# A change to a kernel

A Trainium2 kernel in raw Bass. Each change is traced through the code before it is run; then its result is given, and at the end why.

## The inputs

From the reference program:

~~~python
D_MODEL = 1024
BATCH = 1
SEQ = 1024
DEPTH = 2
GRID_W = 64
CTX_LEN = 256
N_MIXERS = 2
D_RNN = 1024
RG_HEADS = 8
RG_BLOCK = D_RNN // RG_HEADS
RG_CONV = 4
RG_C = 8.0
POOL_WINDOWS = (2, 4, 8, 16)
N_POOL_GROUPS = len(POOL_WINDOWS)
POOL_GROUP = D_MODEL // N_POOL_GROUPS
D_FF = 3 * D_MODEL
FFN_CONV = 3
N_MOD = 6
N_RG_LAYERS = (DEPTH + 1) // 2
N_POOL_LAYERS = DEPTH // 2
EPS = 1e-6
kernel_name = "hybrid_rglru_pool_dit_trunk"
_drawn_inputs = setup_inputs
def setup_inputs(seed: int = 0) -> dict:
    key = jax.random.key(seed)
    ks = iter(jax.random.split(key, 32))
    f32 = jnp.float32
    def nrm(shape, scale):
        return jax.random.normal(next(ks), shape, f32) * scale
    a0 = jax.random.uniform(next(ks), (N_RG_LAYERS, 2, D_RNN), f32, 0.9, 0.999)
    return {
        "x": nrm((BATCH, SEQ, D_MODEL), 1.0),
        "c": nrm((BATCH, D_MODEL), 1.0),
        "ctx": nrm((BATCH, CTX_LEN, D_MODEL), 1.0),
        "c_ctx": nrm((D_MODEL,), 1.0),
        "ada_w": nrm((DEPTH, D_MODEL, N_MOD * D_MODEL), 0.5 * D_MODEL ** -0.5),
        "ada_b": nrm((DEPTH, N_MOD * D_MODEL), 0.01),
        "norm_pre_mix": 1.0 + nrm((DEPTH, D_MODEL), 0.05),
        "norm_post_mix": 1.0 + nrm((DEPTH, D_MODEL), 0.05),
        "norm_pre_ffn": 1.0 + nrm((DEPTH, D_MODEL), 0.05),
        "norm_post_ffn": 1.0 + nrm((DEPTH, D_MODEL), 0.05),
        "rg_w_in": nrm((N_RG_LAYERS, D_MODEL, 2 * D_RNN), D_MODEL ** -0.5),
        "rg_conv_w": nrm((N_RG_LAYERS, RG_CONV, D_RNN), RG_CONV ** -0.5),
        "rg_conv_b": nrm((N_RG_LAYERS, D_RNN), 0.01),
        "rg_gate_a_w": nrm((N_RG_LAYERS, 2, RG_HEADS, RG_BLOCK, RG_BLOCK), RG_BLOCK ** -0.5),
        "rg_gate_a_b": nrm((N_RG_LAYERS, 2, D_RNN), 0.01),
        "rg_gate_x_w": nrm((N_RG_LAYERS, 2, RG_HEADS, RG_BLOCK, RG_BLOCK), RG_BLOCK ** -0.5),
        "rg_gate_x_b": nrm((N_RG_LAYERS, 2, D_RNN), 0.01),
        "rg_lambda": jnp.log(a0) - jnp.log1p(-a0),
        "rg_w_out": nrm((N_RG_LAYERS, D_RNN, D_MODEL), D_RNN ** -0.5),
        "pool_w": nrm((N_POOL_LAYERS, N_POOL_GROUPS, POOL_GROUP, POOL_GROUP), POOL_GROUP ** -0.5),
        "pool_b": nrm((N_POOL_LAYERS, D_MODEL), 0.01),
        "pool_scale": 1.0 + nrm((N_POOL_LAYERS, D_MODEL), 0.1),
        "ffn_w_up": nrm((DEPTH, D_MODEL, 2 * D_FF), D_MODEL ** -0.5),
        "ffn_conv_w": nrm((DEPTH, FFN_CONV, D_FF), FFN_CONV ** -0.5),
        "ffn_conv_b": nrm((DEPTH, D_FF), 0.01),
        "ffn_w_down": nrm((DEPTH, D_FF, D_MODEL), D_FF ** -0.5),
    }
def setup_inputs(seed=0):
    import zlib
    import numpy as np
    out = dict(_drawn_inputs(seed))
    spreads = {}
    factors = {'ctx': 4.244,
     'norm_post_mix': 2.679,
     'norm_post_ffn': 2.917,
     'rg_conv_b': 6.093,
     'rg_gate_a_b': 39.289,
     'rg_gate_x_b': 23.543,
     'pool_b': 8.0,
     'ffn_conv_b': 8.0}
    for name, (base, spread) in spreads.items():
        noise = np.random.default_rng([zlib.crc32(name.encode()), seed]).standard_normal(out[name].shape)
        drawn = base * np.exp(spread * noise) if base else spread * noise
        out[name] = __import__('jax').numpy.asarray(drawn.astype(out[name].dtype))
    for name, factor in factors.items():
        out[name] = (out[name] * factor).astype(out[name].dtype)
    return out
~~~

## The kernel

This version passes the check below. Parts that the changes do not touch are left out, as marked.

~~~python
from contextlib import ExitStack
import concourse.bass as bass
from concourse import mybir
P = 128
D = 1024
T = 1024
NC_ = 256
KT = D // P
HF = 512
NH = 8
FJ = 3 * D // P
GW = 64
GR = T // GW
WINDOWS = (2, 4, 8, 16)
# ... lines 15 to 26 left out
BAND_AT = [0]
for _w in WINDOWS:
    BAND_AT.append(BAND_AT[-1] + (_w + 1) * GW)
# ... lines 30 to 38 left out
def build_trunk(nc, xT, ctxT, params, ada, wA, wB, wC, gatew, poolw, poolcnt, ident_in, outT):
    with ExitStack() as top:
        def sb(name, shape, dt=F32, scope=top):
            return scope.enter_context(nc.sbuf_tensor(name, shape, dt))
        def sem(name):
            return top.enter_context(nc.semaphore(name))
        def overlay(*plan):
            with ExitStack() as scope:
                out = []
                for n, item in enumerate(plan):
# ... lines 49 to 70 left out
        ident = sb("ident", [P, P])
# ... lines 72 to 111 left out
        OPS = {"11": (W_hi["A"], W_lo["A"], 0), "12": (W_hi["A"], W_lo["A"], HF),
# ... lines 113 to 128 left out
        def ready_at(name, t, first=False):
# ... lines 130 to 142 left out
        OUT = {"11": 2, "12": 3, "S4": 6, "S1": 7, "S2": 2, "S3": 3, "22": 2}
        ZT_hi, ZT_lo = overlay(("ZT_hi", [P, KT, T], F32R), ("ZT_lo", [P, KT, T], F32R))
        band, cnt1, edge = overlay(96, ("band", [P, BAND_AT[-1]], F32R), ("cnt1", [P, T]),
                                   ("edge", [P, len(WINDOWS), 2, GW]))
        pool_w, spare = overlay(128 + 1 / 128, ("pool_w", [P, 2, D]), ("spare", [P, 2 * D], F32R))
        cc, cnt_row = overlay(145 + 1 / 128, ("cc", [P, 3, len(WINDOWS) * KT]), ("cnt_row", [P, P]))
        cnt3, = overlay(120 + 1 / 128, ("cnt3", [P, T]))
        cnt = (raw["C"][:], cnt1[:], Ub[:, 0:T], cnt3[:])
        ps = top.enter_context(nc.psum_tensor("ps", [P, 8, 512], F32))
# ... lines 152 to 176 left out
        acc_done, acc_copied = sem("acc_done"), sem("acc_copied")
        ssq_done, rms_made = ([sem(f"{n}{h}") for h in range(2)] for n in ("ssq_done", "rms_made"))
        rstd_made, rb_done = ([sem(f"{n}{h}") for h in range(2)] for n in ("rstd_made", "rb_done"))
        csq_made, cssq_done, crms_made = sem("ctx_sq_made"), sem("ctx_ssq_done"), sem("ctx_rms_made")
        crstd_made, cdiag_made, crb_done = sem("ctx_rstd_made"), sem("ctx_diag_made"), sem("ctx_rb_done")
        cscaled, caffine, chi, hc_ready = sem("ctx_scaled"), sem("ctx_affine"), sem("ctx_hi"), sem("ctx_h_ready")
        x_scaled, affine_made, h_hi = sem("x_scaled"), sem("affine_made"), sem("h_hi")
        h_ready = (sem("h_ready_even"), sem("h_ready_odd"))
        gated_dve, gated_pool = sem("gated_ready_dve"), sem("gated_ready_pool")
        extra_full, extra_hi, extra_ready, out0_done = sem("extra_full"), sem("extra_hi"), sem("extra_ready"), sem("out0_done")
        y_scaled, y_evac = sem("y_scaled"), sem("y_evac")
        x_new = (sem("x_new_even"), sem("x_new_odd"))
        rec_evac, conv_step, u_made = sem("rec_evac"), sem("conv_step"), sem("u_made")
        g_made, tanh_made, exp_made, sqrt_made = sem("g_made"), sem("tanh_made"), sem("exp_made"), sem("sqrt_made")
        mult_made, iu_made, b_made = sem("mult_made"), sem("iu_made"), sem("b_made")
        iu_last = sem("iu_last")
        scan_ctx, scan_done, ysum_made, gy_made = sem("scan_ctx"), sem("scan_done"), sem("ysum_made"), sem("gy_made")
        u_evac, tap_done, conv_a, conv_done = sem("u_evac"), sem("tap_done"), sem("conv_a"), sem("conv_done")
        gelu_done, f_mul, f_hi, f_ready = sem("gelu_done"), sem("f_mul"), sem("f_hi"), sem("f_ready")
        d_done, d_added, d_copied = sem("d_done"), sem("d_added"), sem("d_copied")
        tile_affine, band_step, band_ready = sem("tile_affine"), sem("band_step"), sem("band_ready")
        cols_full, cols_made = sem("cnt_cols_full"), sem("cnt_cols_made")
        cols_step, cols_ready = sem("cnt_cols_step"), sem("cnt_cols_ready")
        z_done, zt_hi, zt_lo = sem("z_done"), sem("zt_hi"), sem("zt_lo")
        cdiag_step, pool_evac, pool_biased = sem("cnt_diag_made"), sem("pool_evac"), sem("pool_biased")
        last_mul, last_hi, last_ready = sem("last_f_mul"), sem("last_f_hi"), sem("last_f_ready")
        cnt_full = [sem(f"cnt_full{g}") for g in range(4)]
        poolw_full, pool_mm, out_done = sem("poolw_full"), sem("pool_mm"), sem("out_done")
        block = top.enter_context(nc.Block())
        def col(name, n=0, w=1):
            c = _COLS[name] + n
            return par[:, bass.ds(c, w)]
        def flat(banks):
            return banks.rearrange("p a b -> p (a b)")
        def hs(h):
            return slice(h * HF, h * HF + HF)
        H_BASE = {0: 0, 1: 16, 2: 32, 4: 48}
        GATED = [(h, k) for h in range(2) for k in range(KT - 1)] + [(0, KT - 1), (1, KT - 1)]
        LO_POOL = [(0, 0), (0, 1), (1, 0), (1, 1), (1, 2)]
        LO_DVE = [(0, k) for k in range(2, KT)] + [(1, k) for k in range(3, KT)]
        def gated_at(h, k):
            return H_BASE[1] + GATED.index((h, k)) + 1
# ... lines 219 to 224 stand in the diff
        def form(q, h):
            if (q, h) == (4, 0):
                return "acc"
            if q == 1 or q and q % 2 == 0:
                return "chain"
            return "late" if q in (3, 7) and h else "tree"
        def adds_to(q, h, chain, pairs, tree=0):
            each = {"chain": chain, "tree": pairs + tree, "late": pairs, "acc": 0}
            return sum(each[form(n, h)] for n in range(q))
        def chain_end(q, h):
            if (q, h) == (1, 1):
                return KT - 1
            if (q, h) == (6, 0):
                return KT - 3
            return KT - 2 if h and q % 2 == 0 else KT
        def evens_to(q, h):
            each = {"tree": 3, "late": 2, "acc": 0}
            return sum(chain_end(n, h) - 1 if form(n, h) == "chain" else each[form(n, h)] for n in range(q))
        def odds_to(q, h):
            return adds_to(q, h, 0, 2)
        def both_to(q, h):
            return trees_to(q, h)
        def trees_to(q, h):
            return sum(form(n, h) == "tree" for n in range(q))
        def square_slot(q, h, p):
            if q in (1, 2):
                return (sq1, sq2)[q - 1][:, p], 0
            if q in (4, 6) and h == 0:
                return (sq4[:, p % 4] if q == 4 else sq6[:, p]), 0
            if q % 2 == 0 and q:
                return (acc + tuple(S))[p % 4], p // 4 * HF
            return acc[p] if p < 2 else S[p % 2], h * HF
        def square_cols(q, h, p):
            src, at = square_slot(q, h, p)
            return src[:, at:at + HF]
        def ssq_bank(q, h):
            return 2 if q in (3, 7) else 6 + h if q == 4 else 4 + h
        def rb_bank(q, h):
            return 3 if q in (3, 7) and h == 0 else 6 + h
        def wait_h(eng, fill, h, k):
            eng.wait_ge(h_ready[k % 2], 8 * (fill // 2) + 4 * h + k // 2 + 1)
        def wait_new(eng, i, h, m):
            eng.wait_ge(x_new[m % 2], 8 * i + 4 * h + m // 2 + 1)
        @block.sync
        def _(sp_):
# ... lines 270 to 296 left out
            sp_.dma_start(ident[:], ident_in).then_inc(const_full, 16)
# ... lines 298 to 345 left out
            sp_.dma_start(cnt_row[0:4 * KT], poolcnt.rearrange("g (i p) -> (g i) p", p=P)).then_inc(cols_full, 16)
# ... lines 347 to 414 left out
            for g in (1, 2, 3, 0):
                if g == 3:
                    sp_.wait_ge(d_done, 8 * FJ)
                sp_.dma_start(cnt[g], poolcnt[g:g + 1, :].to_broadcast([P, T])).then_inc(cnt_full[g], 16)
# ... lines 419 to 428 left out
        def _(pe):
            def product(s, w_cols, pieces, first=True, last=True):
                for w, part in ((W_hi[s], 0), (W_hi[s], 1), (W_lo[s], 0)):
                    for out, hi, lo in pieces:
                        mm = pe.matmul(out, w[:, w_cols:w_cols + P], (hi, lo)[part],
                                       start=first and w is W_hi[s] and part == 0,
                                       stop=last and w is W_lo[s])
                return mm
            def piece(banks, hi, lo, k, h):
                return banks[:, h], hi[:, k, hs(h)], lo[:, k, hs(h)]
            def ada_direct(out):
                pe.wait_ge(e_full, 32)
                pe.wait_ge(e1_full, 32)
                for i, tile in enumerate((E, E_first)):
                    for k in range(KT):
                        mm = pe.matmul(out[:, i:i + 1], tile[:, k], silu_c[:, k, 0:1], start=k == 0, stop=k == KT - 1)
                mm.then_inc(ada_out, 1)
            def unit(s, n, banks):
                pe.wait_ge(w_ready[s], n + 1)
                for k in range(KT):
                    mm = product(s, k * P, [piece(banks, H_hi, H_lo, k, h) for h in range(2)], k == 0, k == KT - 1)
                mm.then_inc(unit_done[s], 1)
            def first_units(fill, units, h, context=None):
                for s, n, banks in units:
                    pe.wait_ge(w_ready[s], n + 1)
                    for k in range(KT):
                        wait_h(pe, fill, h, k)
                        pieces = [piece(banks, H_hi, H_lo, k, h)]
                        if context is not None and h == 1 and s == "A":
                            pe.wait_ge(hc_ready, 1)
                            pieces.append((context, Hc_hi[:, k], Hc_lo[:, k]))
                        mm = product(s, k * P, pieces, k == 0, k == KT - 1)
                    if h == 1:
                        mm.then_inc(unit_done[s], 1)
            def ada_columns(n_red, n, out):
                pe.wait_ge(red_made, n_red)
                for i in range(n):
                    mm = pe.matmul(out[:, i:i + 1], red[:, i], ones[:, 0:1], start=True, stop=True)
                mm.then_inc(ada_out, 1)
            def column_sums(q, h, src, at, first, last):
                for t in range(4):
                    mm = pe.matmul(ps[:, ssq_bank(q, h), 4 * h + t:4 * h + t + 1], src[:, at + t * P:at + t * P + P],
                                   ones[:, 0:1], start=first and t == 0, stop=last and t == 3)
                if last:
                    mm.then_inc(ssq_done[h], 1)
# ... lines 474 to 500 left out
            def add_squares(q, h, ps_):
                for p in ps_:
                    pe.wait_ge(sq_made[h], 8 * q + p + 1)
                    pe.matmul(ps[:, 5], ident[:], square_cols(q, h, p), start=p == 0, stop=p == KT - 1)\
                        .then_inc(acc_done, 1)
            def spread(q, h):
                pe.wait_ge(rstd_made[h], q + 1)
                for t in range(4):
                    mm = pe.matmul(ps[:, rb_bank(q, h), t * P:t * P + P],
                                   rstd[:, 4 * h + t:4 * h + t + 1].to_broadcast([P, P]), ident[:],
                                   start=True, stop=True)
                mm.then_inc(rb_done[h], 1)
# ... lines 513 to 517 left out
            for t in range(2):
                for k in range(KT):
                    mm = pe.matmul(ps[:, 0, t:t + 1], ctx_sq[:, k, t * P:(t + 1) * P], ones[:, 0:1],
                                   start=k == 0, stop=k == KT - 1)
            mm.then_inc(cssq_done, 1)
# ... lines 523 to 532 left out
            for q in (1, 3):
                pe.wait_ge(part_step, 8 * (q + 1))
                for n in range(4):
                    for v in range(2):
                        c = 2 * (4 * q + n) + v
                        mm = pe.matmul(ps[:, 2, c:c + 1], ada_part[:, v, 4 * (q // 2) + n], ones[:, 0:1],
                                       start=True, stop=True)
            mm.then_inc(ada_out, 1)
            norm(0, 0)
            norm(0, 1)
            def head(hd, last=False):
# ... lines 544 to 550 left out
                for gi in range(4):
# ... lines 552 to 558 left out
                    for out, src in ((ps[:, b, 0:NC_], u[:, 0:NC_]), (ps[:, b + 1], u[:, LAT:LAT + HF]),
                                     (ps[:, b + 2], u[:, LAT + HF:TA])):
                        mm = pe.matmul(out, gw[:, gi], src, start=True, stop=True)
                    mm.then_inc(gate_done, 1)
                if not last:
# ... lines 564 to 566 left out
                    for k in range(KT):
                        pieces = [piece(ps[:, 1:3, :], H_hi, H_lo, k, h) for h in range(2)]
                        pieces.append((ps[:, 0, 0:NC_], Hc_hi[:, k], Hc_lo[:, k]))
                        mm = product(s, k * P, pieces, k == 0, k == KT - 1)
                    mm.then_inc(unit_done[s], 1)
# ... lines 572 to 583 left out
            for m in range(KT):
# ... lines 585 to 592 left out
                for k in range(KT - 1):
                    if m == 0:
                        wait_gated(0, k)
                    mm = product(s, k * P, [piece(ps[:, m:m + 1], H_hi, H_lo, k, 0)], k == 0, False)
                mm.then_inc(unit_done[s], 1)
# ... lines 598 to 602 left out
            for m in range(KT):
# ... lines 604 to 606 left out
                for k in range(KT):
# ... lines 608 to 620 left out
                    mm = product(s, k * P, [(ps[:, m % 4], H_hi[:, k, hs(1)], H_lo[:, k, hs(1)])],
                                 k == 0, k == KT - 1)
                mm.then_inc(unit_done[s], 1)
# ... lines 624 to 683 left out
            def quarter(name, t, first=False):
                hi, lo, at = OPS[name]
                right = AGAINST[name]
                pe.wait_ge(op_ready, ready_at(name, t, first))
                for k in range(KT // 2):
# ... lines 689 to 692 left out
                    for w, part in ((hi, 0), (hi, 1), (lo, 0)):
                        mm = pe.matmul(ps[:, OUT[name]], w[:, at + k * P:at + k * P + P], right[part][:, k],
                                       start=k == 0 and w is hi and part == 0,
                                       stop=k == KT // 2 - 1 and w is lo)
                mm.then_inc(op_done, 1)
# ... lines 698 to 725 left out
            def first_pair(L, h):
# ... lines 727 to 731 left out
                for (s, banks), k in order:
# ... lines 733 to 750 left out
                    mm = product(s, k * P, [piece(banks, H_hi, H_lo, k, h)], k == 0, k == KT - 1)
                    if h == 1 and k == KT - 1:
                        mm.then_inc(extra_done if s == "C" else unit_done[s], 1)
            def ffn(L):
                first_pair(L, 0)
                if L == 0:
                    pe.wait_ge(cols_full, 16)
                    pe.matmul(ps[:, 6, 8:8 + 4 * KT], cnt_row[0:4 * KT], ident[0:4 * KT, 0:4 * KT],
                              start=True, stop=True).then_inc(cols_made, 1)
                    ada_columns(4 * NH + 2, 2, ps[:, 6, 0:2])
                norm(2 + 4 * L, 1)
                first_pair(L, 1)
                pe.wait_ge(w_ready["A"], unit_at("A", L, 1) + 1)
                if L == 0:
                    pe.wait_ge(ada_added, NH + 2)
                for k in range(KT):
                    mm = product("A", k * P, [piece(AB67, H_hi, H_lo, k, h) for h in range(2)], k == 0, k == KT - 1)
                mm.then_inc(unit_done["A"], 1)
                if L == 0:
                    pe.wait_ge(u_evac, 2)
                    ada_direct(ps[:, 3, 0:2])
                down(L, 0)
                ffn_step(L, 2)
                with pe.Fori(3, FJ - 1) as j:
                    ffn_step(L, j)
                ffn_step(L, FJ - 1)
                down_last(L)
            ffn(0)
            add_squares(4, 0, range(2, KT))
            norm(4, 0)
            def z_tile(i, hook=False):
                b = 2 * (i % 3)
                if i == 0:
                    pe.wait_ge(poolw_full, 16)
                if i >= 3:
                    pe.wait_ge(zt_lo, i - 2)
                for g in range(4):
                    if hook and g == 2:
                        spread(4, 1)
                    if i % 4 == 0:
                        pe.wait_ge(tile_affine, 2 * i + 2 * g + 2)
                    for k in range(2):
                        c = (g % 2) * 512 + k * 256
                        mm = pe.matmul(ps[:, b + g // 2, (g % 2) * 256:(g % 2) * 256 + 256],
                                       Y[:, 2 * g + k, i * P:i * P + P], pool_w[:, g // 2, c:c + 256],
                                       start=k == 0, stop=k == 1)
                mm.then_inc(z_done, 1)
            def window_sums(n):
                h, mt = n // KT, BOX_TILES[n]
                g, out = mt // 2, ps[:, n % 4]
# ... lines 801 to 828 stand in the diff
                z_tile(i)
            square_sums(4, 1)
            z_tile(3, hook=True)
            for i in range(4, KT):
                z_tile(i)
            for n in range(2 * KT):
                window_sums(n)
                if n == 9:
                    square_sums(5, 0)
                if n == 10:
                    spread(5, 0)
            square_sums(6, 0)
            spread(6, 0)
            ffn(1)
        @block.scalar
        def _(act):
            A = act.activation
            def round_hi(s, n):
                act.wait_ge(raw_full[s], 16 * n + 16)
                if not (isinstance(n, int) and n == 0):
                    act.wait_ge(unit_done[s], n)
                A(W_hi[s][:], raw[s][:], ACT.Copy).then_inc(w_hi[s], 1)
            def round_down(L, j):
                n = DN * L + j
                act.wait_ge(raw_full["C"], 16 * n + 16)
                if not (isinstance(n, int) and n == 0):
                    act.wait_ge(d_done, 8 * (FJ * L + j))
                A(W_hi["C"][:], raw["C"][:], ACT.Copy).then_inc(w_hi["C"], 1)
            def round_op(name, L, j):
                t = step_at(L, j)
                dst, _, at = OPS[name]
                if name in ("S1", "S2", "S4"):
                    act.wait_ge(made, made_at(name, t))
                    src, src_at = So_raw, at
                else:
                    s = "A" if name[0] == "1" else "B"
                    src, src_at = raw[s], at
                    act.wait_ge(raw_full[s], 16 * raw_at(s, L, j) + 16)
                    if name == "S3":
                        act.wait_ge(made, made_at("S3", t))
                    if isinstance(j, int) and j == 2:
                        act.wait_ge(unit_done[s], unit_at(s, L, 1) + 1)
                    else:
                        act.wait_ge(op_done, done_at(name, t - 1))
                A(dst[:, at:at + HF], src[:, src_at:src_at + HF], ACT.Copy).then_inc(op_hi, 1)
# ... lines 874 to 1170 left out
            def z_hi(i):
                act.wait_ge(z_done, i + 1)
                A(ZT_hi[:, i], flat((AB01, AB23, AB45)[i % 3]), ACT.Copy).then_inc(zt_hi, 1)
# ... lines 1174 to 1195 left out
            for n in range(2 * KT):
                h, mt = n // KT, BOX_TILES[n]
                act.wait_ge(pool_evac, n + 1)
                square(5, h, n % KT, Y[:, mt, hs(h)], col("pool_scale", mt), pbs[:, mt:mt + 1])
                A(Y[:, mt, hs(h)], Y[:, mt, hs(h)], ACT.Identity, scale=col("pool_scale", mt),
                  bias=pbs[:, mt:mt + 1]).then_inc(pool_biased, 1)
# ... lines 1202 to 1215 left out
        def _(pool):
            TT = pool.tensor_tensor
            def lo_of_unit(s, n):
                pool.wait_ge(w_hi[s], n + 1)
                TT(W_lo[s][:], raw[s][:], W_hi[s][:].bitcast(F32), ALU.subtract).then_inc(w_ready[s], 1)
            def lo_of_extra(L):
                pool.wait_ge(extra_hi, L + 2)
                TT(W_lo["C"][:], raw["C"][:], W_hi["C"][:].bitcast(F32), ALU.subtract).then_inc(extra_ready, 1)
            def lo_of_odd(i, h, ks=range(1, KT, 2)):
                for k in ks:
                    pool.wait_ge(h_hi, H_BASE[FILL[i]] + 8 * h + k + 1)
                    TT(H_lo[:, k, hs(h)], Y[:, k, hs(h)], H_hi[:, k, hs(h)].bitcast(F32), ALU.subtract)\
# ... lines 1228 to 1237 left out
            def ada_product(e):
# ... lines 1239 to 1244 left out
                TT(dst[:], dst[:], silu_c[:, :, 0:1].to_broadcast([P, KT, P]), ALU.mult).then_inc(e_mul, 1)
# ... lines 1246 to 1253 left out
            def combine(name, L, j):
# ... lines 1255 to 1257 left out
                dst, a, b, op, before = {
                    "S1": (S1_, B1, B2, ALU.add, None), "S2": (S2_, S1_, A1, ALU.subtract, "S1"),
                    "S3": (B1, A1, B1, ALU.subtract, "S1"), "S4": (S4_, A2, S2_, ALU.subtract, "S2")}[name]
                if before is None:
# ... lines 1262 to 1283 left out
            TT(Hc_lo[:], ctx_x[:], Hc_hi[:].bitcast(F32), ALU.subtract).then_inc(hc_ready, 1)
# ... lines 1285 to 1291 left out
            def gated_lo(h, k):
                pool.wait_ge(h_hi, gated_at(h, k))
                TT(H_lo[:, k, hs(h)], Y[:, k, hs(h)], H_hi[:, k, hs(h)].bitcast(F32), ALU.subtract)\
                    .then_inc(gated_pool, 1)
            def head(hd, last=False):
# ... lines 1297 to 1303 left out
                for d in range(1 if last else 2):
                    pool.wait_ge(gate_evac, 4 * hd + 2 * d + 2)
                    TT(IB[d][:], IB[d][:], u[:], ALU.mult).then_inc(iu_made, 1)
# ... lines 1307 to 1310 left out
            TT(W_lo["C"][:], rawC[:], W_hi["C"][:].bitcast(F32), ALU.subtract).then_inc(extra_ready, 1)
# ... lines 1312 to 1338 left out
            def lo_of_op(name, L, j):
                t = step_at(L, j)
                hi, lo, at = OPS[name]
                if name in ("S1", "S2", "S4"):
                    src = So_raw[:, at:at + HF]
                    if name != "S4":
                        pool.wait_ge(made, made_at("S2" if name == "S1" else "S4", t))
                else:
                    src = raw["A" if name[0] == "1" else "B"][:, at:at + HF]
                pool.wait_ge(op_hi, ready_at(name, t, isinstance(j, int) and j == 2))
                TT(lo[:, at:at + HF], src, hi[:, at:at + HF].bitcast(F32), ALU.subtract).then_inc(op_ready, 1)
            def ffn_first(L):
# ... lines 1351 to 1359 left out
                for k in range(KT // 2):
                    pool.wait_ge(t_hi, 16 * L + 12 + k + 1)
                    TT(T_lo[3][:, k], T_raw[3][k], T_hi[3][:, k].bitcast(F32), ALU.subtract)\
# ... lines 1363 to 1365 left out
            def f_remainder(L, j, dst=F_lo):
                pool.wait_ge(f_hi, DN * L + j + 1)
                TT(dst[:], S[1][:], F_hi[:].bitcast(F32), ALU.subtract).then_inc(f_ready, 1)
            def ffn_step(L, j):
# ... lines 1370 to 1375 left out
                if last:
                    pool.wait_ge(lastw_hi, L + 1)
                    TT(W_lo["A"][:], raw["B"][:], W_hi["A"][:].bitcast(F32), ALU.subtract)\
                        .then_inc(lastw_ready, 1)
                    if L == 0:
                        ada_product(2 * j + 1)
                    return
                lo_of_op("11", L, j + 1)
                lo_of_op("12", L, j + 1)
                for name in MADE_ORDER:
                    combine(name, L, j + 1)
                if L == 0:
                    ada_product(2 * j + 1)
                for name in READY_ORDER[2:]:
                    lo_of_op(name, L, j + 1)
            def ffn(L):
                ffn_first(L)
                ffn_step(L, 2)
                with pool.Fori(3, FJ - 1) as j:
                    ffn_step(L, j)
                ffn_step(L, FJ - 1)
                q, i = 3 + 4 * L, 1 + 2 * L
                odd_sums(q, 0)
                odd_sums(q, 1)
                add_odd(i, 0, (1, 3, 5, 7))
                add_odd(i, 1, (1, 3, 5, 7))
            ffn(0)
            pool.wait_ge(ada_out, NH + 1 + FJ)
            pool.memset(edge[:], 1.0).then_inc(band_step, 1)
            for g, w in enumerate(WINDOWS):
                pool.wait_ge(band_step, 2 * g + 1)
                pool.affine_select(edge[:, g], edge[:, g], [[-GW, 2], [-1, GW]], ALU.is_ge, 0.0, base=w // 2,
                                   channel_multiplier=1).then_inc(band_step, 1)
                pool.wait_ge(band_step, 2 * g + 2)
                pool.affine_select(edge[:, g], edge[:, g], [[GW, 2], [1, GW]], ALU.is_ge, 0.0, base=w // 2 - 1,
                                   channel_multiplier=-1).then_inc(band_step, 1)
            pool.wait_ge(band_step, 9)
            pool.memset(edge[GW:P, :, 0], 0.0)
            pool.memset(edge[0:GW, :, 1], 0.0).then_inc(band_step, 1)
            pool.wait_ge(band_step, 10)
            pool.wait_ge(ssq_done[0], 5)
            for g, w in enumerate(WINDOWS):
                rows = band[:, BAND_AT[g]:BAND_AT[g + 1]].rearrange("p (r c) -> p r c", c=GW)
# ... lines 1419 to 1433 stand in the diff
            for s in "AB":
                lo_of_unit(s, unit_at(s, 1))
            for n in (6, 7):
                count_diagonal(n)
            odd_sums(5, 0)
            add_odd(2, 0, (1,))
            odd_sum(5, 1, 3)
            add_odd(2, 0, (3, 5, 7))
            odd_sum(5, 1, 5)
            lo_of_extra(1)
            fill_ffn(1, 0)
            add_odd(2, 1, (1, 3, 5, 7))
            fill_ffn(1, 1)
            ffn(1)
        @block.vector
        def _(dve):
            TT, STT, TS = dve.tensor_tensor, dve.scalar_tensor_tensor, dve.tensor_scalar
            def even_sum(q, h, p):
                dve.wait_ge(sq_made[h], 8 * q + p + 1)
                if p > 2:
                    dve.wait_ge(sum_even[h], evens_to(q, h) + p // 2 - 1)
                to = square_cols(q, h, 0)
                TT(to, to, square_cols(q, h, p), ALU.add).then_inc(sum_even[h], 1)
            def merge_sums(q, h):
                total, odd = square_cols(q, h, 0), square_cols(q, h, 1)
                dve.wait_ge(sum_even[h], evens_to(q, h) + 3)
                dve.wait_ge(sum_odd[h], odds_to(q, h) + 2)
                TT(total, total, odd, ALU.add).then_inc(sum_both[h], 1)
            def last_sum(q, h):
                total = square_cols(q, h, 0)
                dve.wait_ge(sum_both[h], both_to(q, h) + 1)
                dve.wait_ge(sq_made[h], 8 * q + 8)
                TT(total, total, square_cols(q, h, KT - 1), ALU.add).then_inc(sum_last[h], 1)
            def chain_sums(q, h, ps_):
                for p in ps_:
                    dve.wait_ge(sq_made[h], 8 * q + p + 1)
                    if p > 1:
                        dve.wait_ge(sum_even[h], evens_to(q, h) + p - 1)
                    to = square_cols(q, h, 0)
                    TT(to, to, square_cols(q, h, p), ALU.add).then_inc(sum_even[h], 1)
            def even_sums(q, h):
                for p in range(2, KT, 2):
# ... lines 1476 to 1491 left out
            def ada_quad(hd):
# ... lines 1493 to 1495 left out
                for k in range(KT):
                    rows, s_k = quad[:, :, k * P:k * P + P], silu_c[:, k, 0:1]
                    if k == 0:
                        TS(total, rows, s_k, None, ALU.mult).then_inc(quad_step, 1)
                        continue
                    dve.wait_ge(quad_step, 7 * hd + k)
                    if k < KT - 1:
                        STT(total, rows, s_k, total, ALU.mult, ALU.add).then_inc(quad_step, 1)
                    else:
                        dve.wait_ge(ada_out, hd + 1)
                        STT(red[:], rows, s_k, total, ALU.mult, ALU.add).then_inc(red_made, 4)
# ... lines 1507 to 1509 left out
            def coefs(i, L, ffn_part):
                a, o = 48 * L + 24 * ffn_part, 8 * L
                STT(cA[:, i], M[:, a + 8:a + 16], 1.0,
                    col(("npre_mix", "npre_ffn")[ffn_part], o, 8), ALU.add, ALU.mult)
            def shift_steps(L):
                a = 48 * L + 24
                TT(dM[:], M[:, a + 4:a + 8], M[:, a:a + 4], ALU.subtract)
            def gates(i, L, ffn_part):
                a, o = 48 * L + 24 * ffn_part, 8 * L
                return TT(cG[:, i], M[:, a + 16:a + 24], col(("npost_mix", "npost_ffn")[ffn_part], o, 8), ALU.mult)
            def scale_tiles(i, q, h, src, fill=True, ks=range(KT)):
                dve.wait_ge(rb_done[h], q + 1)
                for k in ks:
                    STT(Y[:, k, hs(h)], src[:, k, hs(h)], cA[:, i, k:k + 1], ps[:, rb_bank(q, h)],
                        ALU.mult, ALU.mult).then_inc(x_scaled, 1)
                    if fill and k % 2:
# ... lines 1526 to 1528 left out
                        STT(H_lo[:, e, hs(h)], Y[:, e, hs(h)], M[:, c:c + 1], H_hi[:, e, hs(h)].bitcast(F32),
                            ALU.add, ALU.subtract).then_inc(h_ready[0], 1)
            def gate_tiles(i, q, h, ms):
                dve.wait_ge(rb_done[h], q + 1)
                for m in ms:
                    STT(Y[:, m, hs(h)], Y[:, m, hs(h)], cG[:, i, m:m + 1], ps[:, rb_bank(q, h)],
                        ALU.mult, ALU.mult).then_inc(y_scaled, 1)
# ... lines 1536 to 1554 left out
            TT(sp[:, 3], sp[:, 3], sp[:, 1], ALU.mult).then_inc(softplus_step, 1)
            dve.wait_ge(softplus_step, 10)
            TT(sp[:, 3], sp[:, 3], sp[:, 6], ALU.mult).then_inc(softplus_step, 1)
            TS(sp[:, 7], col("lam", 0, 16), -1.0, 0.0, ALU.mult, ALU.max).then_inc(softplus_step, 1)
# ... lines 1559 to 1562 left out
            TS(s_tanh[:], sp[:, 3], 0.5 * RG_C, None, ALU.mult)
            TS(s_exp[:], sp[:, 3], -RG_C, None, ALU.mult).then_inc(lam_ready, 1)
            TT(pbs[:], col("pool_b", 0, 8), col("pool_scale", 0, 8), ALU.mult)
# ... lines 1566 to 1569 left out
            TT(diag_c[:], ident[:].unsqueeze(1).to_broadcast([P, 2, P]),
               rstd_c[:].unsqueeze(2).to_broadcast([P, 2, P]), ALU.mult).then_inc(cdiag_made, 1)
            dve.wait_ge(silu_done, 1)
            step = 0
            for q in (1, 3):
                dve.wait_ge(ada_first_full[q], 16)
                for k in range(KT):
                    for v in range(2):
                        rows, s_k = ada_first[:, 4 * q:4 * q + 4, k * P:k * P + P], silu_c[:, k, v:v + 1]
                        out = ada_part[:, v, 4 * (q // 2):4 * (q // 2) + 4]
                        if k == 0:
                            TS(out, rows, s_k, None, ALU.mult).then_inc(part_step, 1)
                        else:
                            dve.wait_ge(part_step, step - 1)
                            STT(out, rows, s_k, out, ALU.mult, ALU.add).then_inc(part_step, 1)
                        step += 1
                if q == 1:
                    dve.wait_ge(crb_done, 1)
                    TT(ctx_x[:], ctx_x[:], ps[:, 3, 0:NC_].unsqueeze(1).to_broadcast([P, KT, NC_]), ALU.mult)\
# ... lines 1589 to 1597 left out
            STT(cAc[:], Mc[:, 8:16], 1.0, col("npre_mix", 0, 8), ALU.add, ALU.mult).then_inc(coef_ready, 1)
# ... lines 1599 to 1601 left out
            for k in range(KT):
                TS(ctx_x[:, k], ctx_x[:, k], cAc[:, k:k + 1], Mc[:, k:k + 1], ALU.mult, ALU.add)\
# ... lines 1604 to 1607 left out
            def convolve(hd):
# ... lines 1609 to 1612 left out
                TS(u[:], rec[:, 0:TA], col("rg_conv_w", hd), col("rg_conv_b", hd), ALU.mult, ALU.add)\
                    .then_inc(conv_step, 1)
                for tap in range(1, 4):
                    dve.wait_ge(conv_step, 3 * hd + tap)
                    STT(u[:], rec[:, tap:tap + TA], col("rg_conv_w", tap * NH + hd), u[:], ALU.mult, ALU.add)\
                        .then_inc(conv_step if tap < 3 else u_made, 1)
            def scans(hd, d, iu=iu_made):
                n = 2 * hd + d + 1
                dve.wait_ge(sqrt_made, n)
                STT(TH[d][:], RA[d][:], 1.0, TH[d][:], ALU.add, ALU.mult).then_inc(mult_made, 1)
                dve.wait_ge(mult_made, n)
                dve.wait_ge(iu, n if iu is iu_made else 1)
                TT(IB[d][:], IB[d][:], TH[d][:], ALU.mult).then_inc(b_made, 1)
# ... lines 1626 to 1628 left out
                dve.tensor_tensor_scan(h[0], a[0], b[0], 0.0, ALU.mult, ALU.add).then_inc(scan_ctx, 1)
                dve.wait_ge(scan_ctx, n)
                dve.tensor_tensor_scan(h[1], a[1], b[1], h[0][:, NC_ - 1:NC_], ALU.mult, ALU.add)\
                    .then_inc(scan_done, 1)
            def combine(hd):
# ... lines 1634 to 1637 left out
                TT(Y[:, hd], Y[:, hd], TH[0][:, LAT:TA], ALU.mult).then_inc(gy_made, 1)
            def gated_lo(h, k):
                dve.wait_ge(h_hi, gated_at(h, k))
                TT(H_lo[:, k, hs(h)], Y[:, k, hs(h)], H_hi[:, k, hs(h)].bitcast(F32), ALU.subtract)\
                    .then_inc(gated_dve, 1)
            def head(hd, last=False):
                if last:
# ... lines 1645 to 1647 left out
                    TT(IB[1][:], IB[1][:], u[:], ALU.mult).then_inc(iu_last, 1)
# ... lines 1649 to 1667 left out
            with dve.Fori(1, NH - 1) as hd:
                head(hd)
            head(NH - 1, last=True)
            chain_sums(1, 0, range(1, KT))
            add_ada_bias(ps[:, 7, 0:4], ADA0 + 4 * (NH - 1), 4, NH + 1)
            dve.wait_ge(ada_added, NH + 1)
            gates(1, 0, 1).then_inc(coef_ready, 1)
            norm_scale(1, 0)
            ada_sum(0, 1)
            dve.wait_ge(coef_ready, 2)
            gate_tiles(0, 1, 0, range(KT))
            chain_sums(2, 0, range(1, KT))
            chain_sums(1, 1, range(1, 4))
            norm_scale(2, 0)
            chain_sums(1, 1, (4,))
            scale_tiles(1, 2, 0, X, ks=range(6))
            chain_sums(1, 1, (5, 6))
            scale_tiles(1, 2, 0, X, ks=(6, 7))
            dve.wait_ge(sq_made[1], 16)
            dve.tensor_copy(Y[:, KT - 1, hs(1)], ps[:, 3]).then_inc(y_evac, 1)
            norm_scale(1, 1)
            ada_sum(0, 0)
            dve.wait_ge(y_evac, 2 * KT)
            gate_tiles(0, 1, 1, range(KT))
            chain_sums(2, 1, range(1, chain_end(2, 1)))
            norm_scale(2, 1)
            scale_tiles(1, 2, 1, X)
            def add_down(L, j):
                for m in range(KT):
                    dve.wait_ge(d_done, 8 * (FJ * L + j) + m + 1)
                    b = (4, 0, 6)[m % 3]
                    TT(Y[:, m], Y[:, m], flat(ps[:, b:b + 2, :]), ALU.add).then_inc(d_added, 1)
            def later_coefs():
                add_ada_bias(ps[:, 3, 0:2], 46 + 2 * FJ, 2, NH + 1 + FJ)
                dve.wait_ge(ada_added, NH + 1 + FJ)
                coefs(2, 1, 0)
                coefs(3, 1, 1)
                shift_steps(1)
                gates(2, 1, 0)
                gates(3, 1, 1).then_inc(coef_ready, 1)
                dve.wait_ge(coef_ready, 4)
                dve.wait_ge(cols_step, 1)
# ... lines 1710 to 1715 stand in the diff
                    h, m = divmod(n, KT)
                    dve.wait_ge(d_done, 8 * (FJ * (L + 1) - 2) + n + 1)
                    TT(Y[:, m, hs(h)], Y[:, m, hs(h)], ps[:, (6, 7, 0, 1, 4, 5)[n % 6]], ALU.add)\
                        .then_inc(d_added, 1)
                    if n == 3 and L == 0:
                        ada_sum(FJ - 1, 1)
                    if n == 9 and L == 0:
                        later_coefs()
                    if n in (3, 5, 7):
                        even_sum(q, 0, n - 1)
                    if n == 7:
                        merge_sums(q, 0)
                    if n == 8:
                        last_sum(q, 0)
                    if n in (11, 13):
                        even_sum(q, 1, n - 9)
                    if n == 11:
                        norm_scale(q, 0)
                gate_tiles(i, q, 0, range(4))
                norm_scale(q, 1)
                gate_tiles(i, q, 0, range(4, KT))
                if L == 0:
                    gate_tiles(i, q, 1, range(6))
                    norm_scale(4, 0)
            def right_raws(L):
                i, a, half = 1 + 2 * L, 48 * L + 24, KT // 2
                dve.wait_ge(x_scaled, 16 * i + 16)
                dve.wait_ge(affine_made, AFFINE_BASE[i] + 8)
                def minus(out, x, y):
                    return TT(out, x, y, ALU.subtract)
                for k in range(half):
                    minus(T_raw[0][k], Y[:, k, hs(1)], Y[:, k, hs(0)]).then_inc(t_raw, 1)
                dve.wait_ge(x_saved[1], 64 * (L + 1))
                for k in range(half):
                    if k == 2:
                        taps(L, 0)
                    if k % 2:
                        minus(T_raw[2][k], Y[:, k + half, hs(1)], Y[:, k, hs(1)]).then_inc(t_raw, 1)
                    else:
                        STT(T_raw[2][k], Y[:, k + half, hs(1)], dM[:, k:k + 1], Y[:, k, hs(1)],
                            ALU.add, ALU.subtract).then_inc(t_raw, 1)
                gated(L, 0)
# ... lines 1758 to 1765 left out
                for k in range(half):
# ... lines 1767 to 1769 left out
                    else:
                        c = a + k + half
                        STT(T_raw[3][k], T_raw[1][k], M[:, c:c + 1], Y[:, k + half, hs(0)],
                            ALU.subtract, ALU.subtract).then_inc(t_raw, 1)
                dve.wait_ge(t_raw, 16 * L + 4 * half)
            def right_lo(L, n, ks=range(KT // 2)):
                for k in ks:
                    dve.wait_ge(t_hi, 16 * L + (0, 8, 4, 12)[n] + k + 1)
                    TT(T_lo[n][:, k], T_raw[n][k], T_hi[n][:, k].bitcast(F32), ALU.subtract)\
                        .then_inc(t_lo, 1)
            def conv_left(L, j):
                c = FJ * L + j
                dve.wait_ge(tap_done, c + 1)
                STT(S[0][:], Ub[:, 0:T], col("ffn_conv_w", 72 * L + j), S[0][:], ALU.mult, ALU.add)\
                    .then_inc(conv_a, 1)
            def conv_right(L, j):
                c = FJ * L + j
                dve.wait_ge(conv_a, c + 1)
                STT(S[0][:], Ub[:, 2:T + 2], col("ffn_conv_w", 72 * L + 48 + j), S[0][:], ALU.mult, ALU.add)\
# ... lines 1789 to 1792 left out
            def gated(L, j):
                dve.wait_ge(gelu_done, FJ * L + j + 1)
                if isinstance(j, int) and j < 2:
# ... lines 1796 to 1800 left out
                    TT(S[1][:], S[0][:], flat(AB67 if j else AB45), ALU.mult).then_inc(f_mul, 1)
                else:
                    dve.wait_ge(d_done, 8 * (FJ * L + j))
                    dve.wait_ge(up_added, added_at("v0", step_at(L, j)))
                    TT(S[1][:], S[0][:], V[:], ALU.mult).then_inc(f_mul, 1)
            def ffn_first(L):
                if L == 0:
                    dve.wait_ge(cols_made, 1)
                    dve.wait_ge(ada_out, NH + 2)
                    dve.reciprocal(cc[:, 1], ps[:, 6, 8:8 + 4 * KT]).then_inc(cols_step, 1)
# ... lines 1811 to 1823 left out
            def ffn_step(L, j):
# ... lines 1825 to 1856 left out
                TT(V[:, hs(0)], U2[:], p["22"], ALU.subtract).then_inc(up_added, 1)
# ... lines 1858 to 1864 left out
                for h in range(2):
                    TT(S[1][:, hs(h)], S[0][:, hs(h)], V[:, hs(h)], ALU.mult).then_inc(last_mul, 1)
                for h in range(2):
                    dve.wait_ge(last_hi, 2 * L + h + 1)
                    TT(W_lo["B"][:, hs(h)], S[1][:, hs(h)], W_hi["B"][:, hs(h)].bitcast(F32),
                       ALU.subtract).then_inc(last_ready, 1)
# ... lines 1871 to 1878 left out
            def z_lo(i):
                dve.wait_ge(zt_hi, i + 1)
                TT(ZT_lo[:, i], flat((AB01, AB23, AB45)[i % 3]), ZT_hi[:, i].bitcast(F32), ALU.subtract)\
# ... lines 1882 to 1891 left out
            for n in range(2 * KT):
                h, mt = n // KT, BOX_TILES[n]
                if n < KT and n % 2 == 0:
                    dve.wait_ge(cnt_full[mt // 2], 16)
                dve.wait_ge(pool_mm, n + 1)
                TT(Y[:, mt, hs(h)], ps[:, n % 4], cnt[mt // 2][:, hs(h)], ALU.mult).then_inc(pool_evac, 1)
# ... lines 1898 to 1930 left out
def kernel(**inputs):
# ... lines 1932 to 1957 left out
    cnt = np.stack([(1.0 / np.outer(reach(GR, w), reach(GW, w))).reshape(T) for w in WINDOWS]).astype(np.float32)
# ... lines 1959 to 1970 left out
~~~

## The check

Each version is built for the chip and then run in the instruction-level simulator with its race detector on. The run must end, and the outputs must be finite and agree with the reference within bounds. A version can fail by a data race, a semaphore race, a deadlock, NaN or inf, wrong values, a read of memory that it has not written, or a refusal by the build. The simulator fills memory that was never written with NaN and refuses most reads of bytes that still belong to an earlier tile. The race detector takes semaphore waits and drains, with what follows from them, as order. Queue order serves between TensorE's matmuls and transposes, except in the row-tile case below; on another engine it does not order a compute instruction's write after an earlier compute instruction's read, whatever the distance. It also counts as data races, when nothing orders them, two engines on one PSUM bank and 32-partition quadrant, reads included; two matmuls from different row tiles of one tiling mode into one bank and quadrant; and two Pool instructions in which different Q7 cores both read or both write the same 16 partitions, the cores being counted from each operand's start partition. A wait on an engine's compute instruction covers its earlier compute instructions. Most reads of SBUF or PSUM bytes last written under another tensor's name are refused, padding included.

## Change 1, to the kernel above

~~~diff
--- before.py
+++ after.py
@@ -219,6 +219,13 @@
         FILL = {0: 0, 1: 2, 3: 4}
         AFFINE_BASE = {0: 0, 1: 8, 3: 16}
         BOX_TILES = (6, 7, 4, 5, 2, 3, 0, 1) + tuple(range(KT))
+        BASE = 4
+        EDGES = ((0,), (0, 7), (0, 1, 6, 7), (0, 1, 2, 3, 5, 6, 7))
+        def edges(n):
+            h, g = n // 4, BOX_TILES[2 * n] // 2
+            return [i for i in EDGES[g] if i // 4 == h]
+        def cdiags_to(n):
+            return sum(bool(edges(i)) for i in range(n))
         def cnt_diag(n):
             b = n % 6
             return (W_hi["C"][:], spare[:, 0:D], spare[:, D:2 * D])[b // 2][:, b % 2 * HF:b % 2 * HF + HF]
@@ -801,28 +808,29 @@
                 w = WINDOWS[g]
                 if n == 0:
                     pe.wait_ge(zt_lo, KT)
-                    pe.wait_ge(band_ready, 2 * len(WINDOWS))
+                    pe.wait_ge(band_ready, 3 * len(WINDOWS))
                 if n >= 4:
                     pe.wait_ge(pool_evac, n - 3)
-                if n % 2 == 0:
-                    pe.wait_ge(cdiag_step, n // 2 + 1)
-                own = range(4 * h, 4 * h + 4)
+                own = edges(n // 2)
                 def less_count(z, i, **flags):
                     c = (i - 4 * h) * P
                     return pe.matmul(out[:, c:c + P], z[:, i, mt * P:mt * P + P], cnt_diag(n // 2)[:, c:c + P],
                                      **flags)
-                for i in own:
-                    less_count(ZT_hi, i, start=i == 4 * h, stop=False)
-                for i in range(KT):
+                started = False
+                tiles = [i for i in range(KT) if 2 * i - w // 2 + 1 < 8 * h + 8 and 2 * i + w // 2 + 2 > 8 * h]
+                for i in tiles:
                     first = 2 * i - w // 2 + 1
                     r0, r1 = max(first, 8 * h), min(first + w + 1, 8 * h + 8)
-                    if r0 >= r1:
-                        continue
                     at = BAND_AT[g] + (r0 - first) * GW
                     for z in (ZT_hi, ZT_lo):
-                        pe.matmul(out[:, (r0 - 8 * h) * GW:(r1 - 8 * h) * GW], z[:, i, mt * P:mt * P + P],
-                                  band[:, at:at + (r1 - r0) * GW], start=False, stop=False)
+                        mm = pe.matmul(out[:, (r0 - 8 * h) * GW:(r1 - 8 * h) * GW], z[:, i, mt * P:mt * P + P],
+                                  band[:, at:at + (r1 - r0) * GW], start=not started,
+                                  stop=not own and z is ZT_lo and i == tiles[-1])
+                        started = True
+                if own and n % 2 == 0:
+                    pe.wait_ge(cdiag_step, cdiags_to(n // 2 + 1))
                 for i in own:
+                    less_count(ZT_hi, i, start=False, stop=False)
                     mm = less_count(ZT_lo, i, start=False, stop=i == own[-1])
                 mm.then_inc(pool_mm, 1)
             for i in range(3):
@@ -1419,15 +1427,25 @@
                 TT(rows[:, 0:w + 1:w], edge[:, g], edge[:, g], ALU.mult).then_inc(band_ready, 1)
                 TT(rows[:, 1:w], edge[:, g, 0:1].to_broadcast([P, w - 1, GW]),
                    edge[:, g, 1:2].to_broadcast([P, w - 1, GW]), ALU.add).then_inc(band_ready, 1)
-            pool.wait_ge(cols_ready, 1)
+            pool.wait_ge(cols_ready, 2)
+            for g, w in enumerate(WINDOWS):
+                own = band[:, BAND_AT[g] + (w // 2 - 1) * GW:BAND_AT[g] + (w // 2 + 1) * GW]
+                pool.wait_ge(band_ready, 2 * len(WINDOWS) + g)
+                TT(cnt_row[:], ident[:], cc[:, 0, 8 * g + BASE:8 * g + BASE + 1].to_broadcast([P, P]), ALU.mult)\
+                    .then_inc(band_step, 1)
+                pool.wait_ge(band_step, 12 + g)
+                TT(own, own.bitcast(F32), cnt_row[:], ALU.add).then_inc(band_ready, 1)
             def count_diagonal(n):
                 h, g = n // 4, BOX_TILES[2 * n] // 2
-                if n == 4:
-                    pool.wait_ge(band_ready, 2 * len(WINDOWS))
+                if not edges(n):
+                    return
                 if n >= 6:
                     pool.wait_ge(pool_mm, 2 * (n - 6) + 2)
-                TT(cnt_diag(n).rearrange("p (i c) -> p i c", c=P), ident[:].unsqueeze(1).to_broadcast([P, 4, P]),
-                   cc[:, 0, 8 * g + 4 * h:8 * g + 4 * h + 4].unsqueeze(2).to_broadcast([P, 4, P]), ALU.mult)\
+                i0, m = edges(n)[0], len(edges(n))
+                at = (i0 - 4 * h) * P
+                TT(cnt_diag(n)[:, at:at + m * P].rearrange("p (i c) -> p i c", c=P),
+                   ident[:].unsqueeze(1).to_broadcast([P, m, P]),
+                   cc[:, 2, 8 * g + i0:8 * g + i0 + m].unsqueeze(2).to_broadcast([P, m, P]), ALU.mult)\
                     .then_inc(cdiag_step, 1)
             for n in range(6):
                 count_diagonal(n)
@@ -1710,6 +1728,10 @@
                 TS(cc[:, 2], cc[:, 1], ROUNDER, None, ALU.add).then_inc(cols_step, 1)
                 dve.wait_ge(cols_step, 2)
                 TS(cc[:, 0], cc[:, 2], -ROUNDER, -1.0, ALU.add, ALU.mult).then_inc(cols_ready, 1)
+                dve.wait_ge(cols_ready, 1)
+                counts = cc[:, 0].rearrange("p (g i) -> p g i", i=KT)
+                TT(cc[:, 2].rearrange("p (g i) -> p g i", i=KT), counts,
+                   counts[:, :, BASE:BASE + 1].to_broadcast([P, len(WINDOWS), KT]), ALU.subtract).then_inc(cols_ready, 1)
             def add_down_last(L):
                 i, q = 1 + 2 * L, 3 + 4 * L
                 for n in range(2 * KT):
~~~

### Trace

1. The diff, hunk by hunk.
   - Hunk 1 adds `BASE`, `EDGES`, `edges(n)` and `cdiags_to(n)`, which are pure Python.
   - Hunk 2, PE `window_sums`: the band_ready bound goes from 8 to 12. The cdiag_step wait moves after the band matmuls and counts `cdiags_to`. The band matmuls now open the group in bank `n % 4`, and `own` shrinks to the edge tiles.
   - Hunk 3, Pool: waits for cols_ready 2. A loop over g writes `cnt_row` (inc band_step) and adds it into 128 columns of `band` (inc band_ready). `count_diagonal` skips empty groups, reads cc[:, 2] instead of cc[:, 0], and loses its n == 4 wait.
   - Hunk 4, DVE: after cols_ready 1, writes cc[:, 2] as counts minus the tile-4 counts, inc cols_ready.

2. Hunk 1 values. For n = 0..7, g = BOX_TILES[2n] // 2 gives 3, 2, 1, 0, 0, 1, 2, 3. The edges are [0,1,2,3], [0,1], [0], [0], [], [7], [6,7], [5,6,7].
   Is each omitted tile really equal in count to tile 4? The band offset `2 * i - w // 2 + 1` means output row r sums source rows r-w/2 to r+w/2-1.
   - For w=2 only row 0 is clipped (tile 0).
   - For w=4 rows 0, 1 and 15 are clipped (tiles 0, 7).
   - For w=8 rows 0-3 and 13-15 are clipped (tiles 0, 1, 6, 7).
   - For w=16 rows 0-7 and 9-15 are clipped. Row 9 sits in tile 4 itself, but the base is taken per partition from that tile, so its difference is zero. Tiles 0-3 and 5-7 are listed.
   The table is right.

3. Hunk 2, the cdiag counts. `cdiags_to(n // 2 + 1)` gives 1, 2, 3, 4 for n = 0, 2, 4, 6. There is no wait at n = 8, whose `own` is empty; n = 10, 12, 14 give 5, 6, 7. Pool increments for diagonals 0, 1, 2, 3, 5, 6, 7: seven increments in that order. These agree.

4. Hunk 2, the accumulation group. Does the opening matmul need to cover the bank?
   For n=0 (w=16, h=0), the first tile is i=0 with first=-7, r0=0, r1=8: the whole bank. For n=8 (w=2, h=1), `tiles` begins at i=3, since 6+1+2=9 > 8. Its first is 6, r0=8, r1=9, so only 64 columns carry start.
   The Trainium skill's PSUM page says that `first_mm` clears the written bits of the whole bank in the written quadrants, and a later matmul without it overwrites where the bit is clear. Tiles 4 to 7 then reach the remaining columns, so every column is written.
   For n=8 and n=9, `stop=not own and z is ZT_lo and i == tiles[-1]` closes the group. Otherwise the last `less_count` closes it. Reuse of a bank stays behind `pe.wait_ge(pool_evac, n - 3)`.

5. Hunk 2, the tile filter. `2 * i + w // 2 + 2` equals first+w+1, so the list selects exactly the tiles with r0 < r1. No tile is lost.

6. Hunk 4. `TS(cc[:, 0], cc[:, 2], ...)` reads cc[:, 2] and increments cols_ready to 1. The new DVE `wait_ge(cols_ready, 1)` orders both the read of cc[:, 0] and the overwrite of cc[:, 2] behind it. Counts in cc[:, 0] are negative, so the difference has the sign used by the old subtraction. All operands are fp32 in SBUF, 4 by 8 per partition. Pool's wait for cols_ready 2 covers its reads of cc.

7. Hunk 3, `cnt_row`. Who used it before? SP loaded it and PE read rows 0:32 for cols_made. DVE waited on cols_made before making cc, and cols_ready follows from that. The Pool write of the full [128,128] is therefore ordered after the PE read, and it precedes any read of rows 32 to 127. Operands are SBUF fp32, legal for Pool.

8. Hunk 3, the own block. Columns (w//2-1)*64 to (w//2+1)*64 are rows 2i and 2i+1, 128 columns. Adding `ident` times the tile-4 count puts the negative count on the matching diagonal. The integers stay within 256 in magnitude. Band_ready is 8 after the first loop (two per window). The new loop waits 8, 9, 10, 11, each met by the preceding add, and would end at 12, which PE awaits.

9. Hunk 3, band_step. The new line is `pool.wait_ge(band_step, 12 + g)`. What value does the semaphore hold there?
   - `pool.memset(edge[:], 1.0).then_inc(band_step, 1)`: 1.
   - Two `affine_select` per window: g=0 waits 1 and 2 and ends at 3; g=1 ends at 5; g=2 ends at 7; g=3 ends at 9.
   - `pool.wait_ge(band_step, 9)`, then `pool.memset(edge[GW:P, :, 0], 0.0)` with no increment.
   - `pool.memset(edge[0:GW, :, 1], 0.0).then_inc(band_step, 1)`: 10, confirmed by the next wait for 10.
   - The loop that builds `rows` increments band_ready only.
   - The new loop, g=0: the multiply into `cnt_row` increments band_step to 11. Then the wait is for 12 + 0 = 12.
   Pool cannot issue the next increment (the g=1 multiply) until that wait passes.

10. Could another increment fill the gap? The Pool text from the first memset to the loop is contiguous: the printed lines run up to the assignment of `rows`, and the hunk carries on at the two band TTs. Other engines have omitted lines. However, Pool's waits 1, 2, ... 9, 10 number its own instructions one by one, so a foreign increment not ordered after them would let one of those waits pass early. No printed line on another engine increments band_step. The Trainium skill's hang page names an unsatisfiable semaphore wait as a usual cause of a hang.

11. What follows the stop. Pool never performs `TT(own, ...)`, so band_ready stays at 8. PE's `pe.wait_ge(band_ready, 3 * len(WINDOWS))` wants 12 and stays blocked at n=0 of window_sums. No cdiag_step increment comes either. DVE then blocks on `pool_mm`, ACT on `pool_evac`, and the output is never finished.

12. The removed n == 4 wait. Did `count_diagonal(4)` lose an order? The new loop waits for band_ready 8 at g=0, before any diagonal, so that order is kept. `count_diagonal(6)` and `count_diagonal(7)` still wait for pool_mm 2 and 4.

13. Weighing. The arithmetic, cc and the cdiag counts all close. The self-wait on Pool at g=0 asks for 12 when only 11 can have been reached, on every schedule. No earlier race was found in the changed lines that are reached before it. The forecast is a hang in Pool's new loop, with PE waiting on band_ready behind it.

Verdict before the run: it deadlocks (chance of passing: 3 in 100).

### Result

The version deadlocked.

~~~text
DeadlockException: Deadlock detected!
simulate(): machine quiescent with 54 timeline(s) still parked — deadlock:
  core 0 I-2643: parked on SemWait { wait: SyncWait { sync_type: semaphore, id: 233, ant_name: Some("band_ready"), wait_mode: sem_ge_imm, wait_value: Some(12), wait_reg: None }, receive_overhead_ns: 29 }
  core 0 I-2661: parked on Devi
~~~

## Why change 1 failed

Another version passed the same check. Against the failing version:

~~~diff
--- before.py
+++ after.py
@@ -816,17 +816,22 @@
                     c = (i - 4 * h) * P
                     return pe.matmul(out[:, c:c + P], z[:, i, mt * P:mt * P + P], cnt_diag(n // 2)[:, c:c + P],
                                      **flags)
-                started = False
-                tiles = [i for i in range(KT) if 2 * i - w // 2 + 1 < 8 * h + 8 and 2 * i + w // 2 + 2 > 8 * h]
+                def rows(i):
+                    top = 2 * i - w // 2 + 1
+                    return max(top, 8 * h), min(top + w + 1, 8 * h + 8)
+                tiles = [i for i in range(KT) if rows(i)[0] < rows(i)[1]]
+                tiles.sort(key=lambda i: rows(i) != (8 * h, 8 * h + 8))
+                covered = 8 * h
                 for i in tiles:
-                    first = 2 * i - w // 2 + 1
-                    r0, r1 = max(first, 8 * h), min(first + w + 1, 8 * h + 8)
-                    at = BAND_AT[g] + (r0 - first) * GW
+                    r0, r1 = rows(i)
                     for z in (ZT_hi, ZT_lo):
-                        mm = pe.matmul(out[:, (r0 - 8 * h) * GW:(r1 - 8 * h) * GW], z[:, i, mt * P:mt * P + P],
-                                  band[:, at:at + (r1 - r0) * GW], start=not started,
-                                  stop=not own and z is ZT_lo and i == tiles[-1])
-                        started = True
+                        split = z is ZT_hi and r0 < covered < r1
+                        for a0, a1 in ((r0, covered), (covered, r1)) if split else ((r0, r1),):
+                            at = BAND_AT[g] + (a0 - (2 * i - w // 2 + 1)) * GW
+                            mm = pe.matmul(out[:, (a0 - 8 * h) * GW:(a1 - 8 * h) * GW], z[:, i, mt * P:mt * P + P],
+                                           band[:, at:at + (a1 - a0) * GW], start=i == tiles[0] and z is ZT_hi,
+                                           stop=not own and z is ZT_lo and i == tiles[-1])
+                        covered = max(covered, r1)
                 if own and n % 2 == 0:
                     pe.wait_ge(cdiag_step, cdiags_to(n // 2 + 1))
                 for i in own:
@@ -1433,7 +1438,7 @@
                 pool.wait_ge(band_ready, 2 * len(WINDOWS) + g)
                 TT(cnt_row[:], ident[:], cc[:, 0, 8 * g + BASE:8 * g + BASE + 1].to_broadcast([P, P]), ALU.mult)\
                     .then_inc(band_step, 1)
-                pool.wait_ge(band_step, 12 + g)
+                pool.wait_ge(band_step, 11 + g)
                 TT(own, own.bitcast(F32), cnt_row[:], ALU.add).then_inc(band_ready, 1)
             def count_diagonal(n):
                 h, g = n // 4, BOX_TILES[2 * n] // 2
~~~

The new Pool loop waits for a count that its own engine can never supply. `pool.memset(edge[:], 1.0).then_inc(band_step, 1)` gives 1. Four windows of two `affine_select` give 8 more, so 9, and the memset of `edge[0:GW, :, 1]` gives 10, which `pool.wait_ge(band_step, 10)` confirms. At g=0 the multiply into `cnt_row` raises it to 11, yet the next line is `pool.wait_ge(band_step, 12 + g)`. The next increment, the multiply of g=1, stands behind that wait on the same queue. So `TT(own, ...)` never runs and `band_ready` stays at 8.

The message shows I-2643 parked on `band_ready` with `wait_value: Some(12)`. That is likely the PE wait `pe.wait_ge(band_ready, 3 * len(WINDOWS))`, the downstream victim; the cut-off text does not print the Pool wait.

The repair's `pool.wait_ge(band_step, 11 + g)` asks for 11, 12, 13 and 14, each given by the multiply just before it. This cures the hang and still orders the write of `cnt_row` before its read.

The deciding rule is the code's arithmetic. A chip would hang too (not run): the Trainium skill's page on hangs lists unsatisfiable semaphore waits as a cause.

The trace in hindsight. The forecast was right. Step 9 decided it by numbering every `band_step` increment up to 11 against a wait for 12, and step 11 foresaw the very wait the message prints, `band_ready` at 12. Step 10 had to argue past left-out lines about a foreign increment; the deadlock fits its conclusion. The result does not settle step 4: PE stopped before the first band matmul, so a matmul that adds in some columns and overwrites in others was not run. The skill's per-column rule supports that step for the chip.

To carry over. When a change adds increments to a semaphore already in use that only one engine raises, recount every earlier increment and check that a new wait on the same queue asks no more than the instructions before it can give.
